# A change to a kernel

A Trainium2 kernel in raw Bass. Each change is traced through the code before it is run; then its result is given, and at the end why.

## The inputs

From the reference program:

~~~python
D_MODEL = 2048
BATCH = 1
SEQ = 128
DEPTH = 1
DEC_BATCH = 1
DEC_SEQ = 512
PAST_LEN = 128
GRID_W = 64
HEAD_DIM = 128
N_DIFF_HEADS = 8
DIFF_QK_DIM = HEAD_DIM // 2
N_GQA_HEADS = 8
N_GQA_KV_HEADS = 2
GQA_GROUP = N_GQA_HEADS // N_GQA_KV_HEADS
MIX_WIDTH = (N_DIFF_HEADS + N_GQA_HEADS) * HEAD_DIM
DIFF_QK_W = N_DIFF_HEADS * 2 * DIFF_QK_DIM
DIFF_V_W = N_DIFF_HEADS * HEAD_DIM
GQA_Q_W = N_GQA_HEADS * HEAD_DIM
GQA_KV_W = N_GQA_KV_HEADS * HEAD_DIM
IN_PROJ_W = 2 * DIFF_QK_W + DIFF_V_W + GQA_Q_W + 2 * GQA_KV_W
N_EXPERTS = 16
CAPACITY_FACTOR = 2
D_EXPERT = D_MODEL // 2
Q_BLOCK = 128
ROPE_THETA = 10000.0
NORM_EPS = 1e-6
N_MOD = 6
kernel_name = "hybrid_diff_gqa_ec_diffusion_step"
~~~

The reference program's inputs, by name, type and shape:

~~~text
x_prompt: float32 [1, 128, 2048]
x_sample: float32 [1, 512, 2048]
c: float32 [1, 2048]
cache_diff_k: float32 [1, 1, 128, 8, 2, 64]
cache_diff_v: float32 [1, 1, 128, 8, 128]
cache_gqa_k: float32 [1, 1, 128, 2, 128]
cache_gqa_v: float32 [1, 1, 128, 2, 128]
c_ctx: float32 [2048]
norm1_g: float32 [1, 2048]
norm2_g: float32 [1, 2048]
w_mod: float32 [1, 2048, 12288]
b_mod: float32 [1, 12288]
w_in: float32 [1, 2048, 4608]
w_out: float32 [1, 2048, 2048]
diff_lambda_q1: float32 [1, 64]
diff_lambda_k1: float32 [1, 64]
diff_lambda_q2: float32 [1, 64]
diff_lambda_k2: float32 [1, 64]
diff_subln_g: float32 [1, 128]
gqa_q_norm_g: float32 [1, 128]
gqa_k_norm_g: float32 [1, 128]
w_router: float32 [1, 2048, 16]
w_expert_gate: float32 [1, 16, 2048, 1024]
w_expert_up: float32 [1, 16, 2048, 1024]
w_expert_down: float32 [1, 16, 1024, 2048]
final_norm_g: float32 [2048]
~~~

## The kernel

This version passes the check below. Parts that the changes do not touch are left out, as marked.

~~~python
import math
from contextlib import ExitStack
import numpy as np
import concourse.bass as bass
from concourse import mybir
from concourse.alu_op_type import AluOpType as ALU
F32 = mybir.dt.float32
F32R = mybir.dt.float32r
BF16 = mybir.dt.bfloat16
U32 = mybir.dt.uint32
ACT = mybir.ActivationFunctionType
AX = mybir.AxisListType.X
P = 128
D = 2048
KC = D // P
LAT, CTX = 512, 128
TOK = LAT + CTX
NT = TOK // P
TL = LAT // P
PAST = 128
NB = 512
HD = 128
DH, GH, KVH = 8, 8, 2
# ... lines 24 to 27 left out
NE = 16
DE = 1024
CL, CX = 2 * LAT // NE, 2 * CTX // NE
CAP = CL + CX
EPS = 1e-6
LAM_INIT = 0.8 - 0.6 * math.exp(-0.3 * 0)
GRID_W = 64
DQ = HD // 2
SLOT = 2048
HALF = 1024
RING_A, RING_B, RING_M, RING_O = 4, 2, 2, 4
# ... lines 39 to 44 left out
XCH = 24
CXP = 32
ROW_PAD = 16
# ... lines 48 to 52 left out
PARTS = [(0, 2), (2, 4), (6, 4), (10, 4), (14, 2)]
# ... lines 54 to 87 left out
TURNED = [2, 0, 3, 1]
# ... lines 89 to 98 left out
    at, after = {}, []
# ... lines 100 to 115 left out
def make_steps():
# ... lines 117 to 120 left out
    def parts_of_rows(i, *splits):
        k0, size = PARTS[i]
# ... lines 123 to 214 left out
def build(nc, a, laid, outs):
    (x_prompt, x_sample, cvec, cache_dk, cache_dv, cache_gk, cache_gv, c_ctx, norm1_g, norm2_g, w_mod, b_mod,
     lq1, lk1, lq2, lk2, subln_g, qn_g, kn_g, w_router, final_g) = a
    y_prompt, y_sample, new_dk, new_dv, new_gk, new_gv = outs
    rope, w_mod_q, w_in_b, w_out_b, w_expert = laid
    ctx = ExitStack()
    with ctx:
        def sb(name, shape, dt=F32):
            return ctx.enter_context(nc.sbuf_tensor(name, shape, dt))
        def sem(name):
            return ctx.enter_context(nc.semaphore(name))
        acc_d = nc.dram_tensor("acc_d", [TOK, D], F32, kind="Internal").ap()
# ... lines 227 to 229 left out
        mod_d = nc.dram_tensor("mod_d", [2, 2, D], F32, kind="Internal").ap()
        H0 = 0
# ... lines 232 to 235 left out
        W0 = R0 + RING_B * SLOT
# ... lines 237 to 251 left out
        UNIT_AT = [R0 + NB, L0 + SLOT, L0 + 3 * SLOT, K0, K0 + 2 * SLOT, L0 - SLOT]
        E_AT = [u + SLOT * i for u in UNIT_AT for i in range(2)]
# ... lines 254 to 260 left out
        def at(off, *dims):
            v = arena[:, off:off + int(np.prod(dims))]
            if len(dims) == 2:
                v = v.rearrange("p (a b) -> p a b", a=dims[0])
            elif len(dims) == 3:
                v = v.rearrange("p (a b c) -> p a b c", a=dims[0], b=dims[1])
            elif len(dims) == 4:
                v = v.rearrange("p (a b c d) -> p a b c d", a=dims[0], b=dims[1], c=dims[2])
            return v
# ... lines 270 to 311 left out
        junkD = at(W0 + 4608, NB // 2).bitcast(BF16)
        wr = at(W0 + 4864, KC, NE)
        wrm = at(W0 + 5120, KC, 2, NE)
        logit = at(W0 + 5632, NT, NE)
        aff = at(W0 + 5712, NT, NE)
        tail_T = [at(W0 + 6304, NB)] + [at(W0 + 2048 + NB * i, NB) for i in range(3)] + [at(H0 + 6928, NB)]
        r_rows = at(W0 + 1280, NT, P)
        x1_cols = bass.AP(tensor=arena[:, :].tensor, offset=arena[:, Q0:END].offset,
                          ap=[[END, P], [1, (NT - 1) * D + P], [P, KC]])
        by_kind = at(W0 + 6816 + P, 3, NE)
        assert W0 + 6816 + P + 3 * NE <= E_LAST
        assert 6304 + NB <= 6816 and 2048 + 3 * NB <= 4096 and 1280 + NT * P <= 2048
        oT_hi, oT_lo = [parts_D["oT_hi"][i] for i in HI_AT], parts_D["oT_lo"]
        xs = at(H0, D + ROW_PAD)
        xsP = at(W0 + 4096, D)
        xstage = at(H0 + 2064, KC, CAP)
        xL = at(H0 + 3344, KC, CL)
        xC = at(H0 + 4368, KC, CXP)
        sg = [at(W0 + NB, NB), at(W0 + 2 * NB, NB), at(W0 + 6400, NB)]
        hid = [at(W0 + 3 * NB, DE // 4), at(W0 + 3 * NB + DE // 4, DE // 4), at(W0 + 6144, DE // 4)]
        assert W0 + 6400 + NB <= E_LAST
        FIRST = [(0, 2, 3), (2, 4, 7), (6, 6, 4), (12, 4, 5)]
        hT = [at(H0 + 6928 + DE // 4 * g, 8, 32) for g in range(3)]
# ... lines 335 to 344 stand in the diff
        sublnT = sb("sublnT", [P, 1])
        bmodT = sb("bmodT", [P, 96])
        cT = sb("cT", [P, KC, 32])
        ctmp = sb("ctmp", [P, 32])
        pick = sb("pick", [P, 64])
        modT = sb("modT", [P, 6, 2, KC])
        A1 = sb("A1", [P, 2, KC])
        A2 = sb("A2", [P, 2, KC])
        lams = sb("lams", [P, 2])
        lame = sb("lame", [P, 2])
        neglam = sb("neglam", [P, 1])
        mhalf = sb("mhalf", [P, 8])
        ssx = sb("ssx", [P, NT])
        rstd = sb("rstd", [P, NT])
        ssg = sb("ssg", [P, NT, 4])
        rg = sb("rg", [P, NT, 4])
        mx = sb("mx", [P, 2])
        nmax = sb("nmax", [P, 4, 2])
        ssum = sb("ssum", [P, 4, 2])
        rsum = sb("rsum", [P, 4, 2])
        coef = sb("coef", [P, 1])
        sso = sb("sso", [P, 2, DH])
        ro = sb("ro", [P, 2, DH])
        ss2 = sb("ss2", [P, NT, 4])
        ms2 = sb("ms2", [P, NT])
        rstd2 = sb("rstd2", [P, NT])
        rstdP = sb("rstdP", [P, NT, ROW_PAD])
        cst2 = sb("cst2", [2, 2 * NE])
        ones = at(W0 + 6816, P)[0:2]
        cstB = sb("cstB", [P, 2, NE])
        lmax = sb("lmax", [P, NT])
        affT = at(E_LAST + NB, LAT // 2)[0:4 * NE, :]
        vals = at(W0 + LAT, CL)[0:4 * NE, :]
        idx = at(W0 + LAT + CL, CL)[0:4 * NE, :].bitcast(U32)
        idxf = at(W0 + LAT + 2 * CL, CL)[0:4 * NE, :]
        slots = at(W0 + LAT + 3 * CL, 2, 2, NE)[0:CL]
        later = at(W0 + LAT + 4 * CL, NE)[0:CL, :]
        moved = at(W0 + LAT + 4 * CL + NE, NE)[0:CL, :]
        flip = at(W0 + LAT + 5 * CL, CL)[0:CL, :]
        aff32 = at(W0 + 1024, TL, 2 * NE)
        assert LAT + 6 * CL <= 1024 and 2 * NE <= CL and 4 * NE == CL
# ... lines 386 to 393 stand in the diff
            return ps[:, 512 * i:512 * (i + n)]
        c_in = sem("c_in")
        mod_landed = [sem(f"mod_landed{i}") for i in range(PLACES + RING_M)]
        w_landed = [sem(f"w_landed{i}") for i in range(RING_B)]
        out_landed = [sem(f"out_landed{i}") for i in range(RING_O)]
        mod_used = sem("mod_used")
        mod_done = sem("mod_done")
        mac_done = [sem(f"mac_done{v}") for v in range(2)]
# ... lines 402 to 418 left out
        xused = sem("xused")
# ... lines 420 to 423 left out
        x_in = [sem(f"x_in{t}") for t in range(NT)]
# ... lines 425 to 487 left out
        cols_ready = sem("cols_ready")
        acc_stored = sem("acc_stored")
        raw_stored = sem("raw_stored")
        early_stored = sem("early_stored")
        r_stored = sem("r_stored")
        fg_in = sem("fg_in")
        g2_in = sem("g2_in")
        gathered = sem("gathered")
        xs_scaled = sem("xs_scaled")
# ... lines 497 to 503 stand in the diff
        hT_ready = sem("hT_ready")
        con_out = sem("con_out")
        con_taken = sem("con_taken")
        half_taken = sem("half_taken")
        row_free = sem("row_free")
        y_taken = sem("y_taken")
        gcol_ready = sem("gcol_ready")
        rows_ready = sem("rows_ready")
        scattered = sem("scattered")
        f_squared = sem("f_squared")
        fms_ready = sem("fms_ready")
        frstd_ready = sem("frstd_ready")
        y_ready = sem("y_ready")
# ... lines 517 to 523 left out
        def slot_e(j):
            return E_AT[j % RING_E]
# ... lines 526 to 584 left out
        def unit(u):
# ... lines 586 to 588 left out
            scale = (DQ if j < DH else HD) ** -0.5
# ... lines 590 to 629 left out
        def _(sp):
            sp.dma_start(vrows[0:16, :], cvec.rearrange("o (k p) -> (o k) p", p=P)).then_inc(c_in, 16)
            sp.dma_start(vrows[16:32, :], c_ctx.rearrange("(k p) -> k p", p=P)).then_inc(c_in, 16)
            for t in range(NT):
                sp.dma_start(xrows[:, t, :], x_dram(t)).then_inc(x_in[t], 16)
# ... lines 635 to 666 left out
            for cols, src in ((slice(DH * HD, VW), gv_d), (slice(0, NB), dv_d)):
                sp.dma_start(V[:, 0:TL, cols], src[0:LAT, :].rearrange("(t p) c -> p t c", p=P)).then_inc(v_in, 16)
                sp.dma_start(V[:, NT, cols], src[LAT:TOK, :]).then_inc(v_in, 16)
# ... lines 670 to 677 left out
            for t in range(NT):
                sp.dma_start(x1[:, t, :], x_dram(t)).then_inc(x_in[t], 16)
# ... lines 680 to 686 left out
            for u in range(RING_U, XCH // 2):
                sp.wait_ge(xused, 2 * (u - RING_U) + 2)
                unit_e(0, u)
            with sp.Fori(1, NE - 1) as e:
                for u in range(XCH // 2):
                    sp.wait_ge(xused, e * XCH + (2 * (u - RING_U) + 2))
                    unit_e(e, u)
            def sums_back(t):
                sp.dma_start(finals[t], acc_d[P * t:P * (t + 1), :]).then_inc(x_in[t], 16)
            for u in range(XCH // 2):
                if u == XCH // 2 - TL:
                    sp.wait_ge(scattered, 16 * (NE - 1))
# ... lines 699 to 701 left out
                sp.wait_ge(xused, (NE - 1) * XCH + (2 * (u - RING_U) + 2))
                unit_e(NE - 1, u)
            sums_back(TL)
            for t in range(NT):
                sp.wait_ge(y_ready, t + 1)
# ... lines 707 to 710 left out
            sp.wait_ge(scattered, 16 * (NE + 1))
        @block.tensor
        def _(pe):
# ... lines 714 to 717 left out
            def four_scored(u):
                _, _, comps, _, _, _ = unit(u)
                qs, ks = slice(P * TL, P * NT), slice(LAT + PAST, LAT + PAST + CTX)
                for i, j in enumerate(four_heads(u)):
                    for c in range(comps):
                        rows = slice(0, HD) if comps == 1 else slice(DQ * c, DQ * (c + 1))
# ... lines 724 to 726 left out
            def scores(u):
# ... lines 728 to 739 left out
                for n, (c, lo, hi) in enumerate(parts):
                    if n == 5:
                        pe.wait_ge(tail_scored, TAILS[u])
                    rows = slice(0, HD) if comps == 1 else slice(DQ * c, DQ * (c + 1))
# ... lines 744 to 749 left out
            for step in STEPS:
# ... lines 751 to 756 left out
                elif kind == "cvec":
                    pe.wait_ge(c_in, 32)
                    b = xp_bank(transposes_before(step))
                    pe.transpose(b[:, 0:32], vrows[:, :], ident[0:32, 0:32]).then_inc(xp_done, 1)
                elif kind == "vectors":
                    pe.wait_ge(small_in, 16 * N_SMALL)
                    b = xp_bank(transposes_before(step))
                    pe.transpose(b[:, 0:33], grows[:, :], ident[0:33, 0:33]).then_inc(xp_done, 1)
                elif kind == "bmod":
                    b = xp_bank(transposes_before(step))
                    pe.transpose(b[:, 0:96], brows[:, :], ident[0:96, 0:96]).then_inc(xp_done, 1)
# ... lines 768 to 796 left out
                elif kind == "mod":
# ... lines 798 to 805 left out
                    if n < N_MODA and size == 4:
# ... lines 807 to 812 left out
                        mm.then_inc(mod_used if k < size - 1 else mod_done, 1)
                        continue
                    for c in range(4):
                        x, w = cT[:, 2 * k + c % 2, :], quarter_views(n)[:, 2 * (c % 2) + 1 - c // 2, :]
                        mm = pe.matmul(bank(5)[32 * c:32 * (c + 1), :], x, w, start=(k == 0), stop=(k == size - 1),
                                       skip_group_check=True)
                    mm.then_inc(mod_used if k < size - 1 else mod_done, 1)
# ... lines 820 to 937 left out
            def raw_transposes(n, t):
# ... lines 939 to 942 left out
                rows = by_pairs(x1[:, t, NB * n:NB * (n + 1)])
# ... lines 944 to 946 left out
            def router(n, pair):
                tiles = [t for t in (2 * pair, 2 * pair + 1) if t < NT]
                pe.wait_ge(rt_taken, NT * n + tiles[-1] + 1)
                for r in range(2):
                    for g in range(2 * len(tiles)):
                        t, c = tiles[g // 2], 2 * r + g % 2
                        mm = pe.matmul(bank(7)[32 * g:32 * (g + 1), P * pair:P * (pair + 1)],
                                       wrm[:, 4 * n + c].rearrange("p v e -> p (v e)"),
                                       turned_piece(n, t)[:, P * c:P * (c + 1)], start=False, stop=(n == 3 and r == 1),
                                       skip_group_check=True)
                mm.then_inc(logits_done, len(tiles))
            for i in range(32):
# ... lines 959 to 965 left out
                for t, j in turns:
# ... lines 967 to 971 left out
                    ts, cs = slice(P * t, P * (t + 1)), slice(NB * j, NB * (j + 1))
# ... lines 973 to 1024 left out
            for t in range(TL):
                half = slice(2 * NE * (t // 2), 2 * NE * (t // 2 + 1))
                mm = pe.matmul(bank(1)[half, P * (t % 2):P * (t % 2 + 1)], aff32[:, t, :], ident[:, :], start=True, stop=True,
                               skip_group_check=True)
# ... lines 1029 to 1037 left out
            for n, what in ((0, idxf), (1, vals)):
                for half, rows in ((1, high), (0, low)):
                    mm = pe.matmul(bank(3)[0:CL, NE * (2 * half + n):NE * (2 * half + n + 1)], what, rows, start=True, stop=True,
                                   skip_group_check=True)
# ... lines 1042 to 1048 left out
            pe.matmul(bank(4)[0:CL, 0:2 * NE], flip, slots[:, 1].rearrange("p n e -> p (n e)"), start=True, stop=True,
                      skip_group_check=True).then_inc(route_turned, 1)
            for _ in range(22):
                pe.matmul(bank(0)[:, 0:P], ident[:, :], ident[:, :], start=True, stop=True, skip_group_check=True)
            pe.wait_ge(cols_ready, 2)
            pe.wait_ge(cols_ready, 3)
            pe.matmul(bank(7)[0:NE, 3 * P:3 * P + CAP], off_of[:, :], ident[0:CAP, 0:CAP], start=True, stop=True,
                      skip_group_check=True).then_inc(route_turned, 1)
# ... lines 1057 to 1065 left out
            def landed(e, u):
                pe.wait_ge(xlanded[u % RING_U], e * (16 * (XCH // RING_E)) + 16 * (u // RING_U + 1))
# ... lines 1068 to 1082 left out
            def context_pair(i):
# ... lines 1084 to 1086 left out
                mm.then_inc(xused, 2)
            def down_round(b, qs, w_four, f):
                for q, g in enumerate(qs):
                    mm = pe.matmul(bank(b)[32 * q:32 * q + 32, :], hT[g][:, f, :], w_four[q], start=f == 0, stop=f == 7,
                                   skip_group_check=True)
# ... lines 1092 to 1099 left out
            def expert(e, first):
# ... lines 1101 to 1115 left out
                pe.wait_ge(y_taken, e + 1)
# ... lines 1117 to 1125 left out
                pe.wait_ge(con_taken, e + 1)
                for f in range(3):
                    context_down(f).then_inc(xused, 1)
                for f in range(3, 8):
                    if f % 2 == 0:
                        landed(e, 8 + f // 2)
                    mm = context_down(f)
                    if f == 7:
                        mm.then_inc(con_out, 1)
                    latent_down(f, 0)
                    latent_down(f, 1).then_inc(xused, 1)
# ... lines 1137 to 1144 stand in the diff
            act.activation(ctmp[:, :], vecT[:, 0:32], ACT.Exp, scale=-1.0).then_inc(silu_exp, 1)
            def take(i):
                act.wait_ge(xp_done, i + 1)
                return bank(6 + i % 2)
            def block_out(b):
                o = ORDER.index(b)
                former = [x for x in ORDER[:o] if x in ROWS_BLOCKS]
                keys = len([x for x in ORDER[:o] if x in KEY_BLOCKS])
                stored = len([x for x in ORDER[:o] if x in (8, 4)])
                for t in range(NT):
                    act.wait_ge(proj_done, NT * o + t + 1)
                    if b == 5:
                        act.activation(V[:, t if t < TL else NT, NB:2 * NB], bank(t), ACT.Copy).then_inc(proj_taken, 1)
                        continue
                    if former:
                        act.wait_ge(xp_done, transposes_before(("rows", former[-1], t)) + 1)
# ... lines 1161 to 1164 left out
                    act.activation(prow[:, t, :], bank(t), ACT.Copy).then_inc(proj_taken, 1)
# ... lines 1166 to 1171 left out
            def exps(u):
                t, j, comps, keys, _, scale = unit(u)
# ... lines 1174 to 1176 left out
                if is_four(u):
                    act.activation(four_probs(u), four_probs(u), ACT.Exp, scale=scale).then_inc(exp_done, 1)
                    return
                for c in range(comps):
                    ins = act.activation(E[:, u % 2, c, 0:keys], S_ps(u, c, keys), ACT.Exp,
                                         bias=nmax[:, u % 4, c:c + 1], scale=scale,
                                         accum_out=ssum[:, u % 4, c:c + 1])
                ins.then_inc(exp_done, 1)
            for step in STEPS:
# ... lines 1186 to 1192 left out
                elif kind == "sq":
                    t = step[1]
                    act.wait_ge(x_in[t], 16)
                    if t > 0:
                        act.wait_ge(x_squared, t)
                    act.activation(junkA, xrows[:, t, :], ACT.Square, accum_out=ssx[:, t:t + 1]).then_inc(x_squared, 1)
# ... lines 1199 to 1204 left out
                elif kind == "modcopy":
# ... lines 1206 to 1212 left out
                    act.activation(mstage[:, 0:n], bank(5)[:, 0:n], ACT.Copy).then_inc(mod_copied, 1)
                elif kind == "split":
# ... lines 1215 to 1219 left out
                    act.activation(w_hi, raw, ACT.Copy).then_inc(w_hi_ready, 1)
# ... lines 1221 to 1249 left out
                elif kind == "cache":
# ... lines 1251 to 1253 left out
                    act.activation(kT[:, h0:h0 + n, LAT:LAT + PAST], b[:, 0:n * HD].rearrange("p (h t) -> p h t", h=n),
                                   ACT.Copy).then_inc(xp_taken[i % 2], 1)
            def take_ot(i, b):
                t, r = OT_LIST[i]
                act.wait_ge(ot_done, i + 1)
                at_ = TURNED.index(r)
                dst = oT[:, 4 * at_:4 * at_ + 4, P * t:P * (t + 1)]
                src = b.rearrange("p (h t) -> p h t", h=4)
                if r < 2:
                    act.activation(dst, src, ACT.Copy, scale=sublnT[:, 0:1]).then_inc(ot_taken, 1)
                else:
                    act.activation(dst, src, ACT.Copy).then_inc(ot_taken, 1)
            def take_diff(u):
# ... lines 1267 to 1274 left out
                else:
                    act.activation(orow_of(t)[:, j, :], O_ps, ACT.Copy, scale=rsum[:, u % 4, 0:1]).then_inc(diff_taken, 1)
            def high_out(i):
# ... lines 1278 to 1282 left out
                act.activation(w_hi, raw, ACT.Copy).then_inc(wo_hi, 1)
            def high_head(e):
                act.activation(oT_hi[e][:, :], oT[:, e, :], ACT.Copy).then_inc(o_hi, 1)
# ... lines 1286 to 1314 left out
            act.dma_start(G1, mod_d[0].partition_broadcast(P)).then_inc(g1_in, 16)
# ... lines 1316 to 1324 left out
            def squares(n, tiles):
                for t in tiles:
# ... lines 1327 to 1330 left out
                    act.activation(junkD, x1[:, t, NB * n:NB * (n + 1)], ACT.Square,
                                   accum_out=ss2[:, t, n:n + 1]).then_inc(x1_squared, 1)
            def take_raw(i):
# ... lines 1334 to 1338 left out
                act.activation(turned_piece(n, t), bank(5 + i % 2), ACT.Copy).then_inc(rt_taken, 1)
            def store_rows(n):
                cols = slice(NB * n, NB * (n + 1))
                for dst in (x1_d, acc_d):
# ... lines 1343 to 1359 left out
            act.wait_ge(gathered, 16)
            for k0, n, _ in FIRST:
                cols = slice(P * k0, P * (k0 + n))
                act.activation(xsP[0:CAP, cols].rearrange("c (i r p) -> c i r p", r=2, p=P), by_pairs(xs[0:CAP, cols]), ACT.Copy,
                               scale=xs[0:CAP, D:D + 1]).then_inc(xs_scaled, 1)
            act.wait_ge(cols_ready, 2)
            act.wait_ge(route_turned, 2)
            act.dma_start(fgB, final_g.partition_broadcast(P)).then_inc(fg_in, 16)
# ... lines 1368 to 1403 stand in the diff
                return v.rearrange("o (k p) -> (o k) p", p=P)
            pool.memset(ident[:, :], 0.0).then_inc(ident_half, 1)
            pool.wait_ge(ident_half, 1)
            pool.affine_select(out=ident[:, :], in_=ident[:, :], compare_op=ALU.not_equal, fill=1.0, base=0,
                               pattern=[[-1, P]], channel_multiplier=1).then_inc(ident_ready, 1)
            pool.memset(mhalf[:, :], -0.5).then_inc(const_ready, 1)
            pool.dma_start(brows[:, :], rows16(b_mod)).then_inc(small_in, 16)
            pool.dma_start(grows[0:16, :], rows16(norm1_g)).then_inc(small_in, 16)
# ... lines 1412 to 1417 left out
            def power(out, in_, n, done):
                exponent = mhalf[:, 0:n] if isinstance(n, int) else mhalf[:, 0:n[1]].unsqueeze(1).broadcast_to([P, *n])
                pool.tensor_tensor(out, in_, exponent, ALU.pow).then_inc(done, 1)
            for t in range(NT):
                pool.wait_ge(ms_ready, t + 1)
                power(rstd[:, t:t + 1], ssx[:, t:t + 1], 1, rstd_ready)
# ... lines 1424 to 1434 left out
            pool.dma_start(gains[:, 0, :], qn_g[0].partition_broadcast(P)).then_inc(rope_in, 16)
            pool.dma_start(gains[:, 1, :], kn_g[0].partition_broadcast(P)).then_inc(rope_in, 16)
            for i, v in enumerate((lq1, lq2, lk1, lk2)):
                pool.dma_start(lamv[:, i // 2, i % 2, :], v[0].partition_broadcast(P)).then_inc(rope_in, 16)
# ... lines 1439 to 1448 left out
            for i, m in enumerate((2, 5)):
                for v in range(2):
                    pool.dma_start(mod_d[i, v:v + 1, :], b_mod[0:1, m * D:(m + 1) * D]).then_inc(bias_in, 16)
# ... lines 1452 to 1517 left out
            power(rstd2[:, :], ms2[:, :], NT, rstd2_ready)
            pool.wait_ge(rstd2_ready, 1)
            pool.tensor_copy(r_rows, rstd2[:, :].unsqueeze(2).broadcast_to([P, NT, P])).then_inc(rstd2_ready, 1)
# ... lines 1521 to 1526 left out
            pool.affine_select(out=flip, in_=flip, compare_op=ALU.not_equal, fill=1.0, base=1 - CL,
                               pattern=[[1, CL]], channel_multiplier=1).then_inc(flip_ready, 1)
# ... lines 1529 to 1532 left out
            pool.wait_ge(cols_ready, 1)
            pool.sem_inc(row_free, 1)
            pool.indirect_dma_start(xs[0:CAP, :], None, x1_d[:, :],
                                    bass.IndirectOffsetOnAxis(ap=idxC[:, 0:1], axis=0)).then_inc(gathered, 16)
            pool.wait_ge(acc_stored, N_STORED)
            pool.wait_ge(rt_taken, 4 * NT)
            pool.wait_ge(x1_squared, 4 * NT)
            for t in range(NT):
                pool.tensor_copy(x1[:, t, 3 * NB:D], tail_T[t]).then_inc(x_placed, 1)
            for e in range(NE - 1):
                pool.wait_ge(rows_ready, e + 1)
                pool.indirect_dma_start(acc_d[:, :], bass.IndirectOffsetOnAxis(ap=idxC[:, e:e + 1], axis=0),
                                        xrow_out[0:CAP, :], None, compute_op=ALU.add).then_inc(scattered, 16)
# ... lines 1546 to 1565 stand in the diff
            def link(ins):
                steps[0] += 1
                ins.then_inc(dve_step, 1)
                dve.wait_ge(dve_step, steps[0])
            def bc(v, n, axis=1):
                shape = list(v.shape)
                shape.insert(axis, n)
                return v.unsqueeze(axis).broadcast_to(shape)
# ... lines 1574 to 1578 left out
            def mean_squares(b):
                W, h = (KVH * HD, KVH) if b == 8 else (NB, NB // HD)
                for t in range(NT):
# ... lines 1582 to 1586 left out
                    ins = dve.tensor_reduce(ssg[:, t, 0:h], rz[:, 0:W].rearrange("p (h d) -> p h d", h=h), AX, ALU.add)
                    link(ins)
                dve.tensor_scalar(ssg[:, :, 0:h], ssg[:, :, 0:h], 1.0 / HD, EPS, ALU.mult, ALU.add).then_inc(rowms_ready, 1)
            def shape_rows(b, t):
# ... lines 1591 to 1596 left out
                if b >= 6:
# ... lines 1598 to 1602 left out
                    if t == TL:
                        dve.tensor_tensor(v3, v3, bc(gains[:, 1 if b == 8 else 0, :], h), ALU.mult).then_inc(roped, 1)
# ... lines 1605 to 1664 left out
            def maxima(u):
                t, j, comps, keys, _, scale = unit(u)
# ... lines 1667 to 1674 left out
                dve.tensor_scalar(nmax[:, u % 4, 0:comps], mx[:, 0:comps], -scale, None, ALU.mult).then_inc(max_done, 1)
# ... lines 1676 to 1709 left out
            for step in STEPS:
# ... lines 1711 to 1730 left out
                elif kind == "xn":
                    t = step[1]
                    dve.wait_ge(x_squared, t + 1)
                    dve.tensor_scalar(ssx[:, t:t + 1], ssx[:, t:t + 1], 1.0 / D, EPS, ALU.mult, ALU.add).then_inc(ms_ready, 1)
# ... lines 1735 to 1761 left out
                elif kind == "lam":
                    link(dve.tensor_tensor(lamv[:, 0], lamv[:, 0], lamv[:, 1], ALU.mult))
                    dve.tensor_reduce(lams[:, :], lamv[:, 0], AX, ALU.add).then_inc(lam_sum, 1)
# ... lines 1765 to 1767 left out
                elif kind == "cols":
                    mi, i = step[1], transposes_before(step)
                    m = GROUPS[mi]
                    size = PARTS[mi][1] if mi < len(PARTS) else 4
# ... lines 1772 to 1774 left out
                    if mi < len(PARTS):
                        k0 = PARTS[mi][0]
                        ks = slice(k0, k0 + size)
# ... lines 1778 to 1837 left out
            def head_squares(t, r):
# ... lines 1839 to 1844 left out
                dve.tensor_scalar(sso[:, v, hs], sso[:, v, hs], 1.0 / HD, EPS, ALU.mult, ALU.add).then_inc(oms_ready, 1)
            def head_norms(t, r):
# ... lines 1847 to 1849 left out
                dve.tensor_tensor(od, od, bc(ro[:, t // TL, hs], HD, 2), ALU.mult).then_inc(onorm_ready, 1)
# ... lines 1851 to 1882 left out
            def residual(n):
                for t in range(NT):
                    i = NT * n + t
                    if n == 0:
                        dve.wait_ge(x_in[t], 32)
# ... lines 1888 to 1912 left out
            for i in range(32):
# ... lines 1914 to 1931 left out
                if i == 1:
                    dve.wait_ge(wr_in, 16)
                    for v in range(2):
                        dve.tensor_tensor(wrm[:, :, v, :], wr[:, :, :], bc(A2[:, v, :], NE, 2), ALU.mult).then_inc(router_w, 1)
# ... lines 1936 to 1950 left out
            dve.tensor_scalar(ms2[:, :], ms2[:, :], 1.0 / D, EPS, ALU.mult, ALU.add).then_inc(ms2_ready, 1)
# ... lines 1952 to 1955 left out
            dve.tensor_copy(rstdP[:, :, :], bc(rstd2[:, :], ROW_PAD, 2)).then_inc(ms2_ready, 1)
# ... lines 1957 to 1963 left out
            dve.tensor_tensor(logit[:, :, :], logit[:, :, :], bc(lmax[:, :], NE, 2), ALU.subtract).then_inc(route_ready, 1)
# ... lines 1965 to 1982 left out
            dve.tensor_copy(slots.rearrange("p h n e -> p (h n e)"), bank(3)[0:CL, 0:4 * NE]).then_inc(route_ready, 1)
# ... lines 1984 to 1987 left out
            turned = bank(4)[0:CL, 0:2 * NE]
            dve.scalar_tensor_tensor(out=later, in0=turned[:, 0:NE], scalar=float(LAT // 2), in1=slots[:, 0, 0, :],
# ... lines 1990 to 1993 left out
            dve.tensor_copy(idxC[0:CL, 0:NE], later).then_inc(cols_ready, 1)
            dve.tensor_copy(gateC[CL:CAP, :], bank(2)[CL:CAP, NE:2 * NE])
            dve.tensor_scalar(idxC[0:CX, NE:NE + 1], bank(2)[0:CX, 3 * NE - 1:3 * NE], -float(P), None, ALU.add)
            dve.tensor_tensor(gateC[0:CL, :], turned[:, NE:2 * NE], slots[:, 0, 1, :], ALU.max).then_inc(cols_ready, 1)
            dve.wait_ge(cols_ready, 2)
            dve.wait_ge(out_done, 4 * NT)
            link(dve.tensor_copy(row_of[:, :], idxC[:, 0:NE]))
            link(dve.tensor_scalar(tile_of[:, :], row_of[:, :], float(P), None, ALU.is_ge))
            for t in range(2, NT):
                link(dve.scalar_tensor_tensor(out=tile_of[:, :], in0=row_of[:, :], scalar=float(P * t), in1=tile_of[:, :],
                                              op0=ALU.is_ge, op1=ALU.add))
            dve.scalar_tensor_tensor(out=off_of[:, :], in0=tile_of[:, :], scalar=float(D - P), in1=row_of[:, :],
                                     op0=ALU.mult, op1=ALU.add).then_inc(cols_ready, 1)
            dve.wait_ge(route_turned, 6)
            dve.tensor_copy(offs[:, :], bank(7)[0:NE, 3 * P:3 * P + CAP]).then_inc(route_ready, 1)
            lat, con = slice(0, CL), slice(CL, CAP)
            kinds = ((0, lat), (1, con))
            def scaled(k0, n, b):
                src = bank(b)[:, 0:n * CAP].rearrange("p (k c) -> p k c", k=n)
                for v, cs in kinds:
                    ins = dve.tensor_tensor(xstage[:, k0:k0 + n, cs], src[:, :, cs],
                                            bc(A2[:, v, k0:k0 + n], cs.stop - cs.start, 2), ALU.mult)
# ... lines 2016 to 2022 stand in the diff
                    for c in range(2):
                        cs = slice(DE // 4 * c, DE // 4 * (c + 1))
                        ins = dve.tensor_tensor(hid[g][64 * c:64 * (c + 1), :], bank(g)[0:64, cs], sg[g][0:64, cs], ALU.mult)
                    ins.then_inc(hid_ready, 1)
                    dve.wait_ge(hid_ready, e * 3 + (g + 1))
                    dve.transpose(hT[g].rearrange("p b i -> p (b i)"), hid[g]).then_inc(hT_ready, 1)
                dve.tensor_copy(gcol[:, :], gateC[:, bass.ds(e, 1)]).then_inc(gcol_ready, 1)
            def next_rows(e):
                dve.wait_ge(x_gathered, e + 1)
                for v, cs in kinds:
                    ins = dve.tensor_tensor(xstage[:, :, cs], xstage[:, :, cs], bc(A2[:, v, :], cs.stop - cs.start, 2), ALU.mult)
                ins.then_inc(t1_scaled, 1)
                dve.wait_ge(t1_scaled, e + 2)
                dve.wait_ge(xused, e * XCH + 16)
                shifted(slice(0, KC)).then_inc(xsT_ready, 3)
            def gather_columns(e):
                for c in range(0, CAP, 8):
                    _, places = nc.values_load_multi_w_load_instructions(
                        bass.at_runtime_partition(offs[0:1, c:c + 8], e + 1), engines=[mybir.EngineType.DVE], min_val=0,
                        max_val=(NT - 1) * D + P - 1,
                        skip_runtime_bounds_check_because="places of the top-k's indices, all below the number of tokens")
                    for i, place in enumerate(places):
                        ins = dve.tensor_copy(xstage[:, :, c + i:c + i + 1],
                                              x1_cols[:, bass.ds(place, 1), :].rearrange("p o k -> p k o"))
                ins.then_inc(x_gathered, 1)
            def expert_turn(e):
# ... lines 2049 to 2053 left out
                for n in range(2, 4):
                    ins = dve.tensor_copy(xrow_out[CL:CAP, NB * n:NB * (n + 1)], bank(6)[CXP * n:CXP * n + CX, :])
                ins.then_inc(con_taken, 1)
                dve.wait_ge(gcol_ready, e + 1)
                dve.wait_ge(con_taken, e + 2)
                for h, taken, at_least in ((0, half_taken, e + 1), (1, y_taken, e + 2)):
                    cs = slice(2 * NB * h, 2 * NB * (h + 1))
                    dve.wait_ge(taken, at_least)
                    ins = dve.scalar_tensor_tensor(out=xrow_out[0:CAP, cs], in0=xrow_out[0:CAP, cs], scalar=gcol[:, 0:1],
# ... lines 2063 to 2070 stand in the diff
                if g == len(FIRST) - 1:
                    ins.then_inc(t1_scaled, 1)
                    dve.wait_ge(t1_scaled, 1)
                else:
                    link(ins)
                ins = shifted(slice(k0, k0 + n))
                if g != 2:
                    ins.then_inc(xsT_ready, 1)
            dve.wait_ge(x_placed, NT)
            dve.wait_ge(route_turned, 2)
            for t in (TL, *range(TL)):
                x_k = x1[:, t, :].rearrange("p (k c) -> p k c", k=KC)
                r_t = bank(6)[:, P * t:P * (t + 1)] if t < TL else bank(3)[:, 2 * P:3 * P]
                dve.tensor_tensor(x_k, x_k, bc(r_t, KC), ALU.mult).then_inc(x_normed, 1)
# ... lines 2085 to 2090 stand in the diff
                dve.wait_ge(f_squared, t + 1)
                dve.tensor_scalar(ssf[:, t:t + 1], ssf[:, t:t + 1], 1.0 / D, EPS, ALU.mult, ALU.add).then_inc(fms_ready, 1)
            def final_scale(t, cols=slice(0, D)):
# ... lines 2094 to 2099 stand in the diff
            for t in range(TL):
# ... lines 2101 to 2132 stand in the diff
    cols = []
    for dim in (DQ, HD):
        sec = dim // 2
        inv = (10000.0 ** (-np.arange(0, sec, 2, dtype=np.float32) / sec)).astype(np.float32)
        ang = np.stack([row[:, None] * inv, col[:, None] * inv], axis=1)
        sign = np.array([-1.0, 1.0], np.float32)[None, None, :, None]
        both = np.stack([ang, ang], axis=2)
        cols += [np.cos(both).reshape(LAT, dim), (np.sin(both) * sign).reshape(LAT, dim)]
    return np.concatenate(cols, axis=1).astype(np.float32)
def by_quarters(w):
    v = np.asarray(w)[0, :, 0:2 * D].reshape(KC, P, 2, KC, P)
    chunks = []
    for k0, size in PARTS:
        rows = 8 // size
        part = v[:, :, :, k0:k0 + size].reshape(KC // rows, rows, P, 2, P * size)
        chunks.append(part.transpose(0, 2, 1, 3, 4).reshape(KC // rows, P, 4, NB))
    return np.ascontiguousarray(np.concatenate(chunks))
def by_blocks(w):
    rows, cols = np.asarray(w).shape[1:]
    v = np.asarray(w)[0].reshape(rows // (4 * P), 4, P, cols // NB, NB)
    return np.ascontiguousarray(v.transpose(3, 0, 2, 1, 4)).reshape(rows // (4 * P) * (cols // NB), P, 4, NB)
def by_units(gate, up, down):
    first = [np.asarray(w)[0].reshape(NE, KC // 2, P, 1, 2 * DE) for w in (gate, up)]
    last = np.asarray(down)[0].reshape(NE, DE // P // 2, 2, P, D).transpose(0, 1, 3, 2, 4)
    return np.ascontiguousarray(np.concatenate([np.concatenate(first, axis=3), last], axis=1)).reshape(NE, -1, P, 2 * D)
# ... lines 2158 to 2163 left out
def kernel(**inputs):
# ... lines 2165 to 2180 left out
    outs = [nc.dram_tensor(f"out_{i}", s, F32, kind="ExternalOutput").ap() for i, s in enumerate(_OUTS)]
# ... lines 2182 to 2184 left out
~~~

## The check

Each version is built for the chip and then run in the instruction-level simulator with its race detector on. The run must end, and the outputs must be finite and agree with the reference within bounds. A version can fail by a data race, a semaphore race, a deadlock, NaN or inf, wrong values, a read of memory that it has not written, or a refusal by the build. The simulator fills memory that was never written with NaN and refuses most reads of bytes that still belong to an earlier tile.

## Change 1, to the kernel above

~~~diff
--- before.py
+++ after.py
@@ -335,10 +335,17 @@
         row_of, tile_of, off_of = [at(H0 + 7696 + NE * i, NE)[0:CAP, :] for i in range(3)]
         offs = at(H0 + 7744, CAP)[0:NE, :].bitcast(U32)
         xrow_out = at(H0 + 4880, D)
+        HB = D // 2
+        sum_lat, sum_con = at(H0, HB), at(H0 + HB, NB)
+        end_lat, end_con = at(H0 + 4880, HB), at(H0 + 4880 + HB, NB)
+        g2_lat, g2_con = at(W0 + 4096, HB), at(W0 + 4096 + HB, NB)
+        pair_lat, pair_con, pick_lat, pick_con = [at(W0 + 5632 + P * i, P) for i in range(4)]
+        fg_lat, fg_con = at(W0 + 2048, HB), at(W0 + 2048 + HB, NB)
         assert 4880 + D <= 6928 and L0 - SLOT == H0 + 8192
         G2 = at(W0 + 2048, D)
         fgB = at(E_LAST, D)
         junkF = at(E_AT[1], D)
+        last_tile = at(E_AT[2], D)
         finals = [x1[:, t, :] for t in range(NT)]
         ident = sb("ident", [P, P])
         vecT = sb("vecT", [P, 65])
@@ -386,8 +393,11 @@
         gateC = sb("gateC", [CAP, NE])
         idxC = sb("idxC", [CAP, NE + 1], U32)
         gcol = sb("gcol", [CAP, 1])
+        idx_end = sb("idx_end", [P, 3], U32)
+        gate_end = sb("gate_end", [P, 2])
+        row_gate = sb("row_gate", [CAP, 2])
         ssf = sb("ssf", [P, NT])
-        ssr, rrow = ms2[0:CAP, 0:2], ms2[0:CAP, 2:3]
+        ssr, r_end = ms2[:, 0:3], ms2[:, 3:5]
         rf = sb("rf", [P, NT])
         ps = ctx.enter_context(nc.psum_tensor("ps", [P, 8 * 512], F32))
         def bank(i, n=1):
@@ -497,7 +507,9 @@
         t1_done = sem("t1_done")
         t1_scaled = sem("t1_scaled")
         xsT_ready = sem("xsT_ready")
-        xC_zero = sem("xC_zero")
+        g2_spread = sem("g2_spread")
+        tile_weighted = sem("tile_weighted")
+        sums_paired = sem("sums_paired")
         lat_done = sem("lat_done")
         sig_done = sem("sig_done")
         hid_ready = sem("hid_ready")
@@ -1137,8 +1149,17 @@
             pe.wait_ge(route_ready, 5)
             gathered_transposes((0, 1))
             expert(0, True)
+            pe.wait_ge(cols_ready, 4)
+            for i, picked in enumerate((pick_lat, pick_con)):
+                pe.matmul(bank(7)[:, 2 + 2 * i:4 + 2 * i], picked[0:CAP, :], row_gate[:, :], start=True, stop=True,
+                          skip_group_check=True)
             with pe.Fori(1, NE) as e:
                 expert(e, False)
+            pe.wait_ge(f_squared, NT + 2)
+            pe.matmul(bank(7)[:, 0:1], pair_lat, ssr[:, 0:1], start=True, stop=False, skip_group_check=True)
+            pe.matmul(bank(7)[:, 0:1], pair_lat, ssr[:, 1:2], start=False, stop=True, skip_group_check=True).then_inc(sums_paired, 1)
+            pe.wait_ge(f_squared, NT + 3)
+            pe.matmul(bank(7)[:, 1:2], pair_con, ssr[:, 2:3], start=True, stop=True, skip_group_check=True).then_inc(sums_paired, 1)
         @block.scalar
         def _(act):
             was_taken(act, 0)
@@ -1368,36 +1389,56 @@
             act.wait_ge(g2_stored, 64)
             act.wait_ge(x_placed, NT)
             act.dma_start(G2[0:CL, :], mod_d[1, 0].partition_broadcast(CL)).then_inc(g2_in, 16)
-            act.dma_start(G2[CL:CAP, :], mod_d[1, 1].partition_broadcast(CX)).then_inc(g2_in, 16)
+            act.dma_start(G2[CL:CL + CXP, :], mod_d[1, 1].partition_broadcast(CXP)).then_inc(g2_in, 16)
             act.sem_inc(y_taken, 1)
             def final_squares(t):
                 act.wait_ge(x_in[t], 48)
                 if t > 0:
                     act.wait_ge(f_squared, t)
                 act.activation(junkF, finals[t], ACT.Square, accum_out=ssf[:, t:t + 1]).then_inc(f_squared, 1)
-            for e in range(NE):
+            def hidden(e):
                 for g in range(3):
                     if g < 2:
                         act.wait_ge(lat_done, 2 * e + g + 1)
                     else:
                         act.wait_ge(xused, e * XCH + 16)
                     act.activation(sg[g][0:64, :], bank(g)[64:128, :], ACT.Silu).then_inc(sig_done, 1)
+            for e in range(NE - 1):
+                hidden(e)
                 if e > 0:
                     act.wait_ge(scattered, 16 * e)
-                if e == NE - 1:
-                    for t in range(NT):
-                        final_squares(t)
                 act.wait_ge(con_out, e + 1)
                 for n in range(2):
                     act.activation(xrow_out[CL:CAP, NB * n:NB * (n + 1)], bank(6)[CXP * n:CXP * n + CX, :], ACT.Copy)
                 act.wait_ge(xused, e * XCH + 24)
                 act.activation(xrow_out[0:CL, 0:2 * NB], bank(4, 2)[0:CL, :], ACT.Copy).then_inc(half_taken, 1)
                 act.activation(xrow_out[0:CL, 2 * NB:4 * NB], bank(4, 2)[CL:2 * CL, :], ACT.Copy).then_inc(y_taken, 1)
+            lat, con = slice(0, CL), slice(CL, CL + CXP)
             for h in range(2):
-                act.wait_ge(rows_ready, NE + h)
-                act.wait_ge(f_squared, NT + h)
-                act.activation(junkF[0:CAP, 0:2 * NB], xrow_out[0:CAP, 2 * NB * h:2 * NB * (h + 1)], ACT.Square,
-                               accum_out=ssr[:, h:h + 1]).then_inc(f_squared, 1)
+                act.activation(g2_lat[CL * h:CL * (h + 1), :], G2[lat, HB * h:HB * (h + 1)], ACT.Copy)
+            for n in range(4):
+                ins = act.activation(g2_con[CXP * n:CXP * (n + 1), :], G2[con, NB * n:NB * (n + 1)], ACT.Copy)
+            ins.then_inc(g2_spread, 1)
+            act.wait_ge(g2_spread, 1)
+            act.wait_ge(rows_ready, NE - 1)
+            act.wait_ge(fg_in, 16)
+            for h in range(2):
+                act.activation(fg_lat[CL * h:CL * (h + 1), :], fgB[CL * h:CL * (h + 1), HB * h:HB * (h + 1)], ACT.Copy)
+            for n in range(4):
+                ins = act.activation(fg_con[CXP * n:CXP * (n + 1), :], fgB[CXP * n:CXP * (n + 1), NB * n:NB * (n + 1)], ACT.Copy)
+            ins.then_inc(g2_spread, 1)
+            hidden(NE - 1)
+            act.wait_ge(scattered, 16 * (NE - 1))
+            for t in range(NT):
+                final_squares(t)
+            act.wait_ge(f_squared, NT)
+            act.wait_ge(tile_weighted, 1)
+            act.wait_ge(frstd_ready, NT)
+            act.activation(finals[TL], last_tile, ACT.Copy, scale=rf[:, TL:TL + 1]).then_inc(y_ready, 1)
+            for i, rows in enumerate((end_lat[:, 0:NB], end_lat[:, NB:HB], end_con)):
+                act.wait_ge(rows_ready, NE + i)
+                act.wait_ge(f_squared, NT + i)
+                act.activation(junkF[:, 0:NB], rows, ACT.Square, accum_out=ssr[:, i:i + 1]).then_inc(f_squared, 1)
         @block.gpsimd
         def _(pool):
             def rows16(v):
@@ -1546,20 +1587,25 @@
                 pool.wait_ge(scattered, 16 * (e + 1))
                 pool.sem_inc(row_free, 1)
             pool.wait_ge(xs_scaled, len(FIRST))
-            pool.indirect_dma_start(xs[0:CAP, 0:D], None, acc_d[:, :],
-                                    bass.IndirectOffsetOnAxis(ap=idxC[:, NE - 1:NE], axis=0)).then_inc(gathered, 16)
+            pool.wait_ge(cols_ready, 5)
+            pool.indirect_dma_start(sum_lat, None, acc_d.rearrange("t (h d) -> (t h) d", h=2),
+                                    bass.IndirectOffsetOnAxis(ap=idx_end[:, 0:1], axis=0)).then_inc(gathered, 16)
+            pool.indirect_dma_start(sum_con, None, acc_d.rearrange("t (n d) -> (t n) d", n=4),
+                                    bass.IndirectOffsetOnAxis(ap=idx_end[:, 1:2], axis=0)).then_inc(gathered, 16)
             for t in range(NT):
                 pool.wait_ge(fms_ready, t + 1)
                 power(rf[:, t:t + 1], ssf[:, t:t + 1], 1, frstd_ready)
-            pool.wait_ge(fms_ready, NT + 1)
-            pool.tensor_tensor(rrow, ssr[:, 0:1], mhalf[0:CAP, 0:1], ALU.pow).then_inc(frstd_ready, 1)
-            pool.wait_ge(rows_ready, NE + 2)
+            for i in range(2):
+                pool.wait_ge(fms_ready, NT + 1 + i)
+                power(r_end[:, i:i + 1], r_end[:, i:i + 1], 1, frstd_ready)
+            pool.wait_ge(rows_ready, NE + 3)
             pool.wait_ge(y_out, 16 * TL)
-            pool.indirect_dma_start(y_sample[0], bass.IndirectOffsetOnAxis(ap=idxC[0:CL, NE - 1:NE], axis=0),
-                                    xrow_out[0:CL, :], None).then_inc(scattered, 16)
+            pool.indirect_dma_start(y_sample[0].rearrange("t (h d) -> (t h) d", h=2),
+                                    bass.IndirectOffsetOnAxis(ap=idx_end[:, 0:1], axis=0), end_lat, None).then_inc(scattered, 16)
+            pool.wait_ge(rows_ready, NE + 4)
             pool.wait_ge(c_out, 16)
-            pool.indirect_dma_start(y_prompt[0], bass.IndirectOffsetOnAxis(ap=idxC[0:CX, NE:NE + 1], axis=0),
-                                    xrow_out[CL:CAP, :], None).then_inc(scattered, 16)
+            pool.indirect_dma_start(y_prompt[0].rearrange("t (n d) -> (t n) d", n=4),
+                                    bass.IndirectOffsetOnAxis(ap=idx_end[:, 2:3], axis=0), end_con, None).then_inc(scattered, 16)
         @block.vector
         def _(dve):
             steps = [0]
@@ -2016,7 +2062,10 @@
                 return ins
             def shifted(ks):
                 dve.tensor_tensor(xL[:, ks, :], xstage[:, ks, lat], bc(modT[:, 3, 0, ks], CL, 2), ALU.add)
-                return dve.tensor_tensor(xC[:, ks, 0:CX], xstage[:, ks, con], bc(modT[:, 3, 1, ks], CX, 2), ALU.add)
+                n = ks.stop - ks.start
+                twice = xstage[:, ks, con].unsqueeze(2).broadcast_to([P, n, CXP // CX, CX])
+                shift = modT[:, 3, 1, ks].unsqueeze(2).unsqueeze(3).broadcast_to([P, n, CXP // CX, CX])
+                return dve.tensor_tensor(xC[:, ks, :].rearrange("p k (r c) -> p k r c", c=CX), twice, shift, ALU.add)
             def expert_hidden(e):
                 for g in range(3):
                     dve.wait_ge(sig_done, e * 3 + (g + 1))
@@ -2063,8 +2112,6 @@
                                                    in1=G2[0:CAP, cs], op0=ALU.mult, op1=ALU.mult)
                 ins.then_inc(rows_ready, 1)
             dve.sem_inc(con_taken, 1)
-            dve.memset(xC[:, :, :], 0.0).then_inc(xC_zero, 1)
-            dve.wait_ge(xC_zero, 1)
             for g, (k0, n, b) in enumerate(FIRST):
                 dve.wait_ge(t1_done, g + 1)
                 ins = scaled(k0, n, b)
@@ -2085,6 +2132,17 @@
             dve.wait_ge(g2_in, 32)
             dve.wait_ge(x_normed, NT)
             dve.wait_ge(route_ready, 5)
+            dve.tensor_copy(row_gate[:, 0:1], idxC[:, NE - 1:NE])
+            dve.tensor_copy(row_gate[:, 1:2], gateC[:, NE - 1:NE])
+            for picked, rows, size in ((pick_lat, lat, CL), (pick_con, con, CX)):
+                same = ident[0:CAP, rows].unsqueeze(1).broadcast_to([CAP, P // size, size])
+                dve.tensor_copy(picked[0:CAP, :].rearrange("p (g q) -> p g q", q=size), same)
+            for pair, size in ((pair_lat, CL), (pair_con, CXP)):
+                same = ident[:, :].rearrange("p (g q) -> p q g", q=size)
+                link(dve.tensor_reduce(pair[:, 0:size], same, AX, ALU.add))
+                for at_ in range(size, P, size):
+                    ins = dve.tensor_copy(pair[:, at_:at_ + size], pair[:, 0:size])
+            ins.then_inc(cols_ready, 1)
             with dve.Fori(0, NE - 1) as e:
                 expert_turn(e)
             def final_mean(t):
@@ -2094,6 +2152,15 @@
                 dve.wait_ge(frstd_ready, t + 1)
                 return dve.scalar_tensor_tensor(out=finals[t][:, cols], in0=finals[t][:, cols], scalar=rf[:, t:t + 1],
                                                 in1=fgB[:, cols], op0=ALU.mult, op1=ALU.mult)
+            for h in range(2):
+                dve.tensor_scalar(idx_end[CL * h:CL * (h + 1), 0:1], bank(7)[CL * h:CL * (h + 1), 2:3], 2.0, float(h),
+                                  ALU.mult, ALU.add)
+            for n in range(4):
+                rows = slice(CXP * n, CXP * (n + 1))
+                dve.tensor_scalar(idx_end[rows, 1:2], bank(7)[rows, 4:5], 4.0, float(n), ALU.mult, ALU.add)
+                dve.tensor_scalar(idx_end[rows, 2:3], bank(7)[rows, 4:5], 4.0, float(n - 4 * LAT), ALU.mult, ALU.add)
+            gates = bank(7)[:, 2:6].rearrange("p (i c) -> p i c", c=2)[:, :, 1]
+            dve.tensor_copy(gate_end[:, :], gates).then_inc(cols_ready, 1)
             expert_hidden(NE - 1)
             dve.wait_ge(fg_in, 16)
             final_mean(0)
@@ -2101,32 +2168,36 @@
                 if t + 1 < TL:
                     final_mean(t + 1)
                 final_scale(t).then_inc(y_ready, 1)
+            dve.wait_ge(x_in[TL], 48)
+            dve.tensor_tensor(last_tile, finals[TL], fgB, ALU.mult).then_inc(tile_weighted, 1)
+            final_mean(TL)
             dve.wait_ge(row_free, NE)
+            dve.wait_ge(gathered, 48)
+            dve.wait_ge(g2_spread, 1)
+            dve.wait_ge(xused, NE * XCH)
+            for q in range(2):
+                cs = slice(NB * q, NB * (q + 1))
+                ins = dve.scalar_tensor_tensor(out=end_lat[:, cs], in0=bank(4 + q), scalar=gate_end[:, 0:1], in1=g2_lat[:, cs],
+                                               op0=ALU.mult, op1=ALU.mult)
+            link(ins)
+            for q in range(2):
+                cs = slice(NB * q, NB * (q + 1))
+                dve.tensor_tensor(end_lat[:, cs], end_lat[:, cs], sum_lat[:, cs], ALU.add).then_inc(rows_ready, 1)
             dve.wait_ge(con_out, NE)
-            for n in range(2, 4):
-                ins = dve.tensor_copy(xrow_out[CL:CAP, NB * n:NB * (n + 1)], bank(6)[CXP * n:CXP * n + CX, :])
-            ins.then_inc(con_taken, 1)
-            final_mean(TL)
-            final_scale(TL, slice(0, D // 2))
-            dve.wait_ge(gcol_ready, NE)
-            dve.wait_ge(con_taken, NE + 1)
-            dve.wait_ge(gathered, 32)
-            for h, taken, at_least in ((0, half_taken, NE), (1, y_taken, NE + 1)):
-                cs = slice(2 * NB * h, 2 * NB * (h + 1))
-                dve.wait_ge(taken, at_least)
-                link(dve.scalar_tensor_tensor(out=xrow_out[0:CAP, cs], in0=xrow_out[0:CAP, cs], scalar=gcol[:, 0:1],
-                                              in1=G2[0:CAP, cs], op0=ALU.mult, op1=ALU.mult))
-                dve.tensor_tensor(xrow_out[0:CAP, cs], xrow_out[0:CAP, cs], xs[0:CAP, cs], ALU.add).then_inc(rows_ready, 1)
-            final_scale(TL, slice(D // 2, D)).then_inc(y_ready, 1)
-            dve.wait_ge(f_squared, NT + 2)
-            link(dve.tensor_tensor(ssr[:, 0:1], ssr[:, 0:1], ssr[:, 1:2], ALU.add))
-            dve.tensor_scalar(ssr[:, 0:1], ssr[:, 0:1], 1.0 / D, EPS, ALU.mult, ALU.add).then_inc(fms_ready, 1)
-            dve.wait_ge(frstd_ready, NT + 1)
-            for h in range(2):
-                cs = slice(2 * NB * h, 2 * NB * (h + 1))
-                ins = dve.scalar_tensor_tensor(out=xrow_out[0:CAP, cs], in0=xrow_out[0:CAP, cs], scalar=rrow,
-                                               in1=fgB[0:CAP, cs], op0=ALU.mult, op1=ALU.mult)
-            ins.then_inc(rows_ready, 1)
+            link(dve.scalar_tensor_tensor(out=end_con, in0=bank(6), scalar=gate_end[:, 1:2], in1=g2_con,
+                                          op0=ALU.mult, op1=ALU.mult))
+            dve.tensor_tensor(end_con, end_con, sum_con, ALU.add).then_inc(rows_ready, 1)
+            def end_mean(i):
+                dve.wait_ge(sums_paired, i + 1)
+                dve.tensor_scalar(r_end[:, i:i + 1], bank(7)[:, i:i + 1], 1.0 / D, EPS, ALU.mult, ALU.add).then_inc(fms_ready, 1)
+            end_mean(0)
+            dve.wait_ge(g2_spread, 2)
+            for i, (rows, weights) in enumerate(((end_lat, fg_lat), (end_con, fg_con))):
+                dve.wait_ge(frstd_ready, NT + 1 + i)
+                dve.scalar_tensor_tensor(out=rows, in0=rows, scalar=r_end[:, i:i + 1], in1=weights, op0=ALU.mult, op1=ALU.mult)\
+                    .then_inc(rows_ready, 1)
+                if i == 0:
+                    end_mean(1)
 def rope_tables():
     t = np.arange(LAT)
     row, col = (t // GRID_W).astype(np.float32), (t % GRID_W).astype(np.float32)
~~~

### Trace

1. Hunks in order.
- Views: `sum_lat/con` at H0, `end_lat/con` at H0+4880, `g2_*` at W0+4096, `pair_*`/`pick_*` at W0+5632, `fg_*` at W0+2048, `last_tile` at E_AT[2].
- New `idx_end`, `gate_end`, `row_gate`; `ssr`, `r_end` on 128 partitions of `ms2`.
- `xC_zero` goes; `g2_spread`, `tile_weighted`, `sums_paired` come.
- PE: two pick matmuls into bank 7, columns 2..5; three pair matmuls into columns 0..1.
- ACT: G2 context rows widen to 64..95; spreading copies; last expert split off; final scale of tile 4; three squares.
- Pool: two gathers, two powers, two scatters by `idx_end`.
- DVE: `shifted` fills all 32 `xC` columns; memset removed; pick/pair tables; index arithmetic; new tail.

2. Space, in words (CL=64, CX=16, CAP=80, HB=1024). `sum_*` covers H0..H0+1536, inside `xs`. `end_*` covers H0+4880..6416, inside `xrow_out`. `g2_*` covers W0+4096..5632, on `xsP`. The four tables cover W0+5632..6144, ending where `hid[2]` starts. `fg_*` covers W0+2048..3584, on `G2`. New named tensors add a few words.

3. Are the tables at W0+5632 written after `xsP` is last read? DVE waits `t1_done >= g+1` for all four FIRST groups earlier in its stream, so the transposes that read `xsP` are finished. `logit` and `aff` were consumed before routing ended. `g2_*` is written on ACT after 15 experts. Closed.

4. DVE neighbours in the table block. `row_gate` reads `idxC`, `gateC`, behind the earlier `dve.wait_ge(cols_ready, 2)`. The `pair` copies read columns 0..size after `link(tensor_reduce)` and write disjoint columns. The last copy raises `cols_ready` to 4. It covers the earlier DVE writes, since the Trainium skill page "PSUM — Partial Sum Buffer" gives the VectorE queue as strict FIFO. Increments to 4 and 5 both come from DVE, after `off_of` made 3.

5. Pick matmuls: `pe.wait_ge(cols_ready, 4)` precedes them. Bank 7 was last read for `offs`, earlier on DVE, so that read is finished. Neither pick matmul increments anything. DVE reads columns 2..5 only after 15 `expert_turn` trips, which wait through `y_taken` on ACT, which waits `xused >= e*24+24`. Those increments for e=1..14 come from later matmuls, and matmuls complete in program order. `start=True` on the second pick clears written-bits only; columns 2..3 keep their data. Whether `expert` uses bank 7 is in lines left out; the printed ones use banks 0..2 and 4..6.

6. Index values. `pick_lat[c, g*64+q]` is 1 where c=q, so partition p gets the row and gate of slot p%64. Index = 2·row+h for partitions 64h..64h+63, matching `(t h) d`. Bank 4+q holds half h in partitions 64h.., columns 512q.., as the loop's copies from `bank(4, 2)[0:CL]` and `[CL:2*CL]` show. `g2_lat[64h.., cs]` is G2 columns 1024h+cs. Consistent.
For context, partition p gets slot 64+p%16, index 4·row+n with n=p//32. Each index therefore occurs twice in a quadrant. The output index is 4·(row−512)+n, range 0..511, given context rows 512..639; the old column subtracted 128 from a value formed in lines left out.

7. Do the doubled context rows carry equal data? `shifted` writes `xC` columns 16..31 as a copy of 0..15, so bank 6 rows 16..31 of each quadrant repeat rows 0..15. `g2_con`, `sum_con`, gate and `fg_con` repeat likewise. `pair_con` is 1 where p≡m mod 32, so four quarters are summed once each, giving the full row for 1/D. The scatter is a plain copy with repeated indices. The Trainium skill page "DMA: Bandwidth & Descriptors" warns that indices must be unique and that one writer's data is kept; both writers hold equal values, so the result is right. It says nothing on whether a detector flags this.

8. G2 overwritten by `fg_*`. ACT reads G2 for the spread, waits `g2_spread >= 1`, then `rows_ready >= 15`, the last DVE reader (expert 14). The last expert reads `g2_*` only. Closed. ACT's G2 read follows `g2_in` through DVE's wait for 32, then `hT_ready`/`con_taken`, PE and `con_out`. `fg_in` is waited on directly.

9. Gathers into `sum_*`. Pool has waited `scattered >= 240`, `xs_scaled`, `cols_ready >= 5`. `gathered` runs 16, then 48; DVE waits for the full 48, so two DMAs on one semaphore are safe. ACT's wait for 16 lies long before.

10. `end_*` writes: `row_free >= 16` means the scatter of expert 14 has read `xrow_out`. `xused >= 384` covers banks 4 and 5. `con_out >= 16` covers bank 6. ACT no longer reads those banks for expert 15, so no engine pair meets there. The `end_con` multiply is linked before the add.

11. Counts. `rows_ready`: 15 from the loop, 16 and 17 for the latent halves, 18 context, 19 and 20 after scaling. ACT waits 16, 17, 18; pool waits 19, 20. `f_squared`: 5, then 6, 7, 8; PE waits 7 and 8. `fms_ready` and `frstd_ready` reach 7. `scattered` ends at 17·16, as SP expects. No cycle: DVE's `final_mean(4)` needs five squares, which need `x_in` 48 and `scattered` 240, both independent of the tail. Dropped `half_taken`, `y_taken`, `con_taken` increments for expert 15 have no printed waiter above e+1=16.

12. `y_ready` now has two sources. DVE gives 1..4. ACT gives 5 after `frstd_ready >= 5`, which follows `final_mean(4)`, issued after the four `final_scale`. Order is fixed. ACT's write of `finals[4]` follows `f_squared >= 5` and `tile_weighted`.

13. `last_tile` at E_AT[2] is the first half of unit slot 1. With six slots, expert 15 puts units 1 and 7 there; both are gate/up units (down uses units 8..11), consumed at `xused` 15·24+16. DVE's `expert_hidden(15)` waits `sig_done` for g=2, which follows exactly that count. The load of unit 7 landed before PE read it. `junkF` in slot 0 rests on the same count.

14. Bank 7 at the end. Matmul 1 and 2 write column 0, `sums_paired` becomes 1, DVE `end_mean(0)` reads column 0 on all 128 partitions. PE meanwhile waits `f_squared >= 8` and writes column 1 of the same bank with `start=True`. What orders them? `f_squared` 8 needs `rows_ready` 18, which DVE raises before `end_mean(0)` in its stream. ACT's third square needs only `rows_ready >= 18` and `f_squared >= 7`. Nothing that `end_mean(0)` raises on `fms_ready`, nor the `frstd_ready` that follows it, reaches PE. So after `f_squared` hits 7, ACT's square followed by matmul 3 runs beside matmuls 1–2 followed by DVE's read. The PSUM page states that two engines on one bank and quadrant collide even on disjoint columns. The pair is unordered on every schedule. The printed passing code offers no settled case: whether the detector tracks PSUM by bank or by bytes is not shown, and the bytes here are disjoint.

15. Weighing. Values, counts and SBUF reuse close. Two risks remain: the unordered PE write and DVE read in bank 7 (step 14), and the repeated scatter index with equal data (step 7), which comes later. The first is a real missing order, and a PSUM bank conflict counts as a data race, so that is the forecast. A pass follows only if disjoint columns are accepted.

Verdict before the run: it fails with a data race (chance of passing: 42 in 100).

### Result

The version failed with a data race.

~~~text
PsumBankConflict: PSUM bank conflict (core 0): PE WRITE(ps) and the earlier DVE READ(ps) both use PSUM bank 7, partitions 0-31, and nothing orders them: the earlier instruction is DVE instruction #2673 and engine PE is only synchronized with DVE instructions through #2672.
Prior Instruction I-12687 : DVE TensorScalarPtr wait:S[sums_paired]>=1 out=[dt.float32@ms2_set+3:[[5, 128], [1, 1]]] in=[dt.float32@ps_set+3584:[[4096, 128], [1, 1]], 0.00048828125, 0.000001] op0=AluOpType.mult reverse0=False op1=AluOpType.add reverse1=False apply_transpose=False is_tensor_scalar_addr=False is_scalar_tensor_tensor=False is_tensor_tensor_scan=False negate_second_output=False  update:S[fms_ready]++1
Current Instruction I-6892 :  PE Matmult wait:S[f_squared]>=8 out=[dt.float32@ps_set+3585:[[4096, 128], [1, 1]]] in=[dt.float32@ms2_set+2:[[5, 128], [1, 1]], dt.float32@arena_set+48256:[[51584, 128], [1, 128]]] start_tensor_calc=True stop_tensor_calc=True tile_size=(128, 128) tile_position=(0, 0)  update:S[sums_paired]++1
~~~

## Trying a fix

Step 14 found it. The PE write at `ps_set+3585` is the `pair_con` matmul; the earlier DVE read at `ps_set+3584`, #2673, is `end_mean(0)`. PE is synchronized only through #2672; a wait for that read's own `fms_ready` increment, the sixth, `NT + 1`, would cover it.

~~~diff
--- before.py
+++ after.py
@@ -1160,4 +1160,5 @@
             pe.matmul(bank(7)[:, 0:1], pair_lat, ssr[:, 1:2], start=False, stop=True, skip_group_check=True).then_inc(sums_paired, 1)
             pe.wait_ge(f_squared, NT + 3)
+            pe.wait_ge(fms_ready, NT + 1)
             pe.matmul(bank(7)[:, 1:2], pair_con, ssr[:, 2:3], start=True, stop=True, skip_group_check=True).then_inc(sums_paired, 1)
         @block.scalar
~~~

`end_mean(0)` raises `fms_ready` to 6 on completion, after reading column 0, so the last matmul can no longer meet it in bank 7. It needs only `sums_paired` 1, already given, so no cycle forms; increment 7 also comes from DVE, later. Counts and space are unchanged. The remaining risk lies in the tail not yet checked, chiefly the scatter of `end_con`, whose indices repeat with equal data. Chance of passing: 77 in 100.

The patched version passed the check.

The run confirms that `pe.wait_ge(fms_ready, NT + 1)` orders the third pair matmul after the read by `end_mean(0)`, without a deadlock; the patched version was not run on a chip. The patch cures the fault. It gives up only the overlap of that matmul with the read; no part of the change is lost. Writing the context sum to a bank with no open reader would be another place to mend.

## Why change 1 failed

The deciding rule is in the message and in the Trainium skill page "PSUM — Partial Sum Buffer": two engines on one bank and quadrant need an order, even on disjoint columns. Before the change there were no pair matmuls: DVE added `ssr[:, 0:1]` and `ssr[:, 1:2]` in SBUF, so no sum passed through PSUM at the end.

By that page a chip is harmed when the two overlap: `PSUM_COLLISION`, status 1004, and likely a wrong value read (not run).

The trace in hindsight. The forecast was right. Step 14 decided it, and its counts 7, 8 and 18 and its bank rule hold. The message settles the doubt left there: between two engines on a PSUM bank, as here, the detector goes by bank and partitions, not by bytes. The repeated scatter index of step 7 stands unchanged in the patched version, so the check accepts it; that says nothing about the chip. One detail of step 5 is false: `offs` was not the last read of bank 7. The entry `(2, 4, 7)` of `FIRST` makes `scaled` read bank 7 after that, later in DVE's stream. That read too comes before the increment of `cols_ready` to 4, so the step's conclusion for the pick matmuls holds. Steps 5, 6 and 13 rested on left-out lines: the banks used by `expert`, the context row numbers, and the value of `RING_U`. The six entries of `UNIT_AT` and down in units 8..11 (`by_units`, `landed(e, 8 + f // 2)`) are printed.

To carry over. When a change places several small matmul results in neighbouring columns of one PSUM bank, check that each matmul is ordered, before or after, against every VectorE or ScalarE access to the same bank and quadrant, whatever its columns, or that the two use different banks or different quadrants.
